# Two transformer blocks: gated dual attention, convolutional feed-forward, linear attention, SwiGLU

A Trainium2 kernel in Tile, and a series of changes to it. Each change is traced through the code, then its result is given.

One core keeps 256 tokens in transposed layout and streams the large weight matrices once, as `raw` tiles of up to 1,024 columns loaded from the `sync` queue. `weights` splits each tile that it loads into `hi` and `lo` F32R parts on ScalarE and VectorE, and TensorE sums three products per tile into PSUM banks. The modulation vectors `mod[0]` to `mod[5]` are made column by column: `mod_fetch` loads two `raw` tiles and queues them in `colq`, and `mod_reduce` later folds them into one column; after the first batches a `credit` counter in `weights` decides when the next `mod_step` is due. Attention steps wait in `bg` and are pumped between weight tiles. Activations live in 65 one-buffer slots of the `ar` pool, and Tile orders everything through tile accesses and slot releases.

## The inputs

The reference program's inputs, by name, type and shape:

~~~text
x: float32 [1, 256, 2048]
c: float32 [1, 2048]
w_ada: float32 [1, 2048, 12288]
b_ada: float32 [1, 12288]
g_mix: float32 [1, 2048]
w_in: float32 [1, 2048, 11344]
w_o_sb: float32 [1, 1024, 2048]
w_o_dsa: float32 [1, 1024, 2048]
w_out: float32 [1, 2048, 2048]
rel_bias: float32 [32, 8]
g_ffn: float32 [1, 2048]
w_gate: float32 [1, 2048, 5632]
w_up: float32 [1, 2048, 5632]
conv_w: float32 [1, 3, 5632]
conv_b: float32 [1, 5632]
w_down: float32 [1, 5632, 2048]
g_final: float32 [2048]
norm_g_2: float32 [1, 2, 2048]
gla_w_in_2: float32 [1, 2048, 6160]
gla_w_a2_2: float32 [1, 16, 1024]
gla_b_a_2: float32 [1, 1024]
gla_g_norm_2: float32 [1, 512]
gla_w_out_2: float32 [1, 2048, 2048]
pool_w_2: float32 [0, 4, 512, 512]
pool_scale_2: float32 [0, 2048]
diff_w_in_2: float32 [0, 2048, 6144]
diff_q_gain_2: float32 [0, 128]
diff_k_gain_2: float32 [0, 128]
diff_lambda_2: float32 [0, 4, 128]
diff_sub_gain_2: float32 [0, 256]
diff_w_out_2: float32 [0, 2048, 2048]
rel_bias_2: float32 [32, 16]
ffn_w_gu_2: float32 [1, 2048, 11264]
ffn_w_down_2: float32 [1, 5632, 2048]
~~~

## The kernel

This version passes the check below. Parts that the changes do not touch are left out, as marked.

~~~python
from collections import deque
from contextlib import ExitStack
import numpy as np
import concourse.bass as bass
import concourse.tile as tile
from concourse import mybir
from concourse._compat import with_exitstack
F32 = mybir.dt.float32
F32R = mybir.dt.float32r
I32 = mybir.dt.int32
AF = mybir.ActivationFunctionType
ALU = mybir.AluOpType
P = 128
S = 256
D = 2048
KD = D // P
FF = 5632
KF = FF // P
NH = 8
NIX = 16
TOPK = 64
EPS = 1e-6
NEG = -1e30
QSCALE = 128.0 ** -0.5
N_SLOTS = 65
LEVELS = (128, 64, 32, 16, 8, 4, 2, 1)
class Core:
    def __init__(self, ctx, tc, ap):
        self.tc, self.nc, self.ap = tc, tc.nc, ap
        self.wp = ctx.enter_context(tc.tile_pool(name="wp", bufs=3))
        self.cp = ctx.enter_context(tc.tile_pool(name="cp", bufs=1))
        self.sp = ctx.enter_context(tc.tile_pool(name="sp", bufs=3))
        self.ar = ctx.enter_context(tc.tile_pool(name="ar", bufs=1))
        self.dp = ctx.enter_context(tc.tile_pool(name="dp", bufs=1, space=bass.MemoryType.DRAM))
        self.ps = ctx.enter_context(tc.tile_pool(name="ps", bufs=4, space=bass.MemoryType.PSUM))
# ... lines 36 to 41 left out
        self.mark = None
        self.dso, self.sbo = [None] * NH, [None] * NH
    def alloc(self, dt=F32):
        i = self.slots.popleft()
        t = self.ar.tile([P, 512], dt, name=f"slot{i}", tag=f"slot{i}", bufs=1)
        self.held[id(t)] = (i, t)
        return t
    def big(self, dt=F32):
        return self.ar.tile([P, 2048], dt, name="big", tag="big", bufs=1)
    def free(self, *ts):
        for t in ts:
            self.slots.append(self.held.pop(id(t))[0])
    def scr(self, n):
        if n <= S:
            return self.sp.tile([P, S], F32, name="t1", tag="t1", bufs=7)
        return self.sp.tile([P, 512], F32, name="t2", tag="t2", bufs=4)[:, :n]
    def acc(self):
        return self.ps.tile([P, 2, S], F32, name="acc", tag="acc", bufs=4)
    def misc(self):
        return self.ps.tile([P, 512], F32, name="misc", tag="misc", bufs=4)
    def pump(self, n=1):
        for _ in range(n):
            if self.bg:
                self.bg.popleft()()
    def drain(self):
        while self.bg:
            self.bg.popleft()()
    def raw(self):
        return self.wp.tile([P, 1024], F32, name="raw", tag="raw", bufs=9)
    def weights(self, src, n):
        nc = self.nc
        with self.tc.high_priority(offset=120):
            raw = self.raw()
            nc.sync.dma_start(raw[:, :n], src)
            hi = self.wp.tile([P, 1024], F32R, name="hi", tag="hi", bufs=3)
            lo = self.wp.tile([P, 1024], F32R, name="lo", tag="lo", bufs=3)
            self.mark = nc.scalar.copy(hi[:, :n], raw[:, :n])
            nc.vector.tensor_sub(lo[:, :n], raw[:, :n], hi[:, :n])
        self.credit += self.rate
        if self.credit >= 1.0:
            self.credit -= 1.0
            self.mod_step()
        return hi, lo
    def dense_b(self, src, kt, hs, evac, pump=0):
        nc = self.nc
        acc = self.acc()
        k = 0
        while k < kt:
            kn = min(8, kt - k)
            hi, lo = self.weights(src[:, k * P:(k + kn) * P], kn * P)
            for j in range(kn):
                w = slice(j * P, (j + 1) * P)
                x = hs[k + j]
                nc.tensor.matmul(acc, hi[:, w], x, start=(k + j == 0), stop=False, skip_group_check=True)
                nc.tensor.matmul(acc[:, 1], lo[:, w], x[:, 0], start=False, stop=(k + j == kt - 1),
                                 skip_group_check=True)
            k += kn
            self.pump(pump)
        evac(acc)
    def mm3(self, out, hi, lo, x, first, last):
        nc = self.nc
        mm = dict(skip_group_check=True)
        nc.tensor.matmul(out, hi, x[:, 0], start=first, stop=False, **mm)
        nc.tensor.matmul(out, hi, x[:, 1], start=False, stop=False, **mm)
        nc.tensor.matmul(out, lo, x[:, 0], start=False, stop=last, **mm)
    def dense_3(self, src, kt, hs, evac, pump=0):
        acc = self.acc()[:, 0]
        for k in range(0, kt, 8):
            hi, lo = self.weights(src[:, k * P:(k + 8) * P], 1024)
            for j in range(8):
                w = slice(j * P, (j + 1) * P)
                self.mm3(acc, hi[:, w], lo[:, w], hs[k + j], k + j == 0, k + j == kt - 1)
            self.pump(pump)
        evac(acc)
    def dense_wide(self, src, kt, hs, evacs, pump=0):
        nc = self.nc
        nn = len(evacs)
        kn = 8 // nn
        accs = [self.acc() for _ in evacs]
        for k0 in range(0, kt, kn):
            hi, lo = self.weights(src[:, k0 * nn * P:(k0 + kn) * nn * P], 1024)
            for j in range(8):
                k, acc = k0 + j // nn, accs[j % nn]
                w = slice(j * P, (j + 1) * P)
                x = hs[k]
                nc.tensor.matmul(acc, hi[:, w], x, start=(k == 0), stop=False, skip_group_check=True)
                nc.tensor.matmul(acc[:, 1], lo[:, w], x[:, 0], start=False, stop=(k == kt - 1),
                                 skip_group_check=True)
            self.pump(pump)
        for acc, evac in zip(accs, evacs):
            evac(acc)
    def dense_a(self, src, hs, evac, pump=0):
        nc = self.nc
        a2 = (self.acc(), self.acc())
# ... lines 136 to 150 left out
    def evac_sum(self, out, acc, r=None, scale=1.0):
        nc = self.nc
        t = self.scr(256)
        nc.scalar.copy(t, acc[:, 1])
        nc.vector.tensor_add(out, acc[:, 0], t)
        if r is not None:
            nc.vector.scalar_tensor_tensor(out, out, scale, r, op0=ALU.mult, op1=ALU.mult)
    def put_split(self, dst, src):
        nc = self.nc
        nc.scalar.copy(dst[:, :S], src)
        nc.vector.tensor_sub(dst[:, S:], src, dst[:, :S])
    @staticmethod
    def hl(slot):
        return slot.rearrange("p (a b) -> p a b", a=2)
    def mod_fetch(self, offset=120):
        if not self.modq:
            return
        ci, j = self.modq.popleft()
        raws = []
        with self.tc.high_priority(offset=offset):
            for hf in range(2):
                raws.append(self.raw())
                self.nc.sync.dma_start(raws[-1], self.ap["w_ada"][ci * KD + j, :, hf * 1024:(hf + 1) * 1024])
        self.colq.append((ci, j, raws))
    def mod_reduce(self):
        nc = self.nc
        ci, j, raws = self.colq.popleft()
        n = ci * KD + j
        m = self.mod[ci][:, j:j + 1]
        for hf, raw in enumerate(raws):
            init = m if hf else self.vec["b_ada"][:, n:n + 1]
            nc.vector.tensor_tensor_reduce(out=raw, in0=raw, in1=self.c_act[:, hf * 1024:(hf + 1) * 1024], scale=1.0,
                                           scalar=init, op0=ALU.mult, op1=ALU.add, accum_out=m)
        return ci, j
    def mod_step(self):
        if self.colq:
            self.mod_reduce()
        self.mod_fetch()
    def stat_begin(self, two=False):
        self.st = self.alloc()
        self.st_two, self.st_n = two, 0
    def stat_add(self, x, k, g=None):
        nc = self.nc
        w = 512 if self.st_two else S
        self.sq = dst = self.st if self.st_n == 0 else self.scr(w)
        nc.scalar.activation(dst[:, :S], x, AF.Square)
        if self.st_two:
            nc.scalar.activation(dst[:, S:], x, AF.Square, scale=g[:, k:k + 1])
        if 0 < self.st_n < KD - 1:
            nc.vector.tensor_add(self.st[:, :w], self.st[:, :w], dst[:, :w])
        self.st_n += 1
        if self.st_n == KD - 2 and self.mark is not None:
            with self.tc.issue_after(self.mark.ins):
                nc.scalar.activation(self.warm, self.eps, AF.Sqrt)
    def rstd(self, out, ms, dim):
        nc = self.nc
        nc.scalar.activation(out, ms, AF.Sqrt, bias=self.eps, scale=1.0 / dim)
        nc.vector.reciprocal(out, out)
    def spread(self, out, col):
        nc = self.nc
        m = self.misc()
        dg = self.scr(256)
        for t in range(2):
            c = slice(t * P, (t + 1) * P)
            nc.vector.tensor_scalar_mul(dg[:, c], self.ident, col[:, t:t + 1])
        nc.tensor.matmul(m[:, :S], self.ones, dg, start=True, stop=True)
        nc.scalar.copy(out, m[:, :S])
    def token_sums(self, out, parts):
        for i, st in enumerate(parts):
            self.nc.tensor.matmul(out, self.ones, st, start=(i == 0), stop=(i == len(parts) - 1))
    def stat_end(self):
        nc = self.nc
        m = self.misc()
        self.rs = self.alloc()
        r1, r2 = self.rs[:, :S], self.rs[:, S:]
        if not self.st_two:
            self.token_sums(m[:, :S], (self.st[:, :S], self.sq[:, :S]))
            self.free(self.st)
            self.rstd(r1, m[:, :S], D)
            return r1
        for i, st in enumerate((self.st, self.sq)):
            for q in range(4):
                nc.tensor.matmul(m[:, q:q + 1], st[:, q * P:(q + 1) * P], self.ones[:, 0:1],
                                 start=(i == 0 and q == 0), stop=(i == 1 and q == 3), skip_group_check=True)
        self.free(self.st)
        self.rt = self.sp.tile([P, 4], F32, name="rt", tag="rt", bufs=2)
        rt = self.rt
        self.rstd(rt[:, :2], m[:, :2], D)
        nc.vector.tensor_mul(rt[:, 2:4], rt[:, :2], rt[:, :2])
        nc.vector.tensor_mul(rt[:, 2:4], rt[:, 2:4], m[:, 2:4])
        self.rstd(rt[:, 2:4], rt[:, 2:4], D)
        nc.vector.tensor_mul(rt[:, 2:4], rt[:, 2:4], rt[:, :2])
        self.spread(r2, rt[:, 2:4])
        self.spread(r1, rt[:, :2])
        return r1, r2
    def h_mod(self, x, k, rstd, g, sh):
        nc = self.nc
        u, v = self.scr(256), self.scr(256)
        gc, sc = g[:, k:k + 1], sh[:, k:k + 1]
        nc.vector.tensor_mul(u, x, rstd)
        s = self.alloc(F32R)
        nc.scalar.activation(s[:, :S], u, AF.Identity, bias=sc, scale=gc)
        nc.vector.tensor_scalar(v, u, gc, sc, op0=ALU.mult, op1=ALU.add)
        nc.vector.tensor_sub(s[:, S:], v, s[:, :S])
        return s
    def h_scaled(self, x, gc):
        nc = self.nc
        s = self.alloc(F32R)
        nc.scalar.activation(s[:, :S], x, AF.Copy, scale=gc)
        nc.vector.scalar_tensor_tensor(s[:, S:], x, gc, s[:, :S], op0=ALU.mult, op1=ALU.subtract)
        return s
    def setup(self):
        nc, ap = self.nc, self.ap
        self.ones = self.cp.tile([P, P], F32, name="ones")
        nc.vector.memset(self.ones, 1.0)
        self.eps = self.cp.tile([P, 1], F32, name="eps")
        nc.vector.memset(self.eps, EPS)
        self.warm = self.cp.tile([P, 1], F32, name="warm")
        self.mod = [self.cp.tile([P, KD], F32, name=f"mod{i}") for i in range(6)]
        self.c_act = self.big()
        nc.scalar.preload_act_table_set("silu_and_others")
        nc.sync.dma_start(self.c_act[0:1, :], ap["c"])
        self.vec = {}
        off = 0
        self.vt = self.cp.tile([P, sum(w for _, w in VECS)], F32, name="vecs")
# ... lines 276 to 278 left out
    def load_consts(self):
        nc, ap = self.nc, self.ap
        cst = self.cp.tile([P, 512], F32, name="cst")
        nc.sync.dma_start(cst, ap["cst"])
        self.ident, self.tri, self.u2, self.ut = cst[:, :128], cst[:, 128:256], cst[:, 256:512], cst[:, 256:384]
    def rel_bias(self):
        nc, ap = self.nc, self.ap
        oh = self.alloc()
        nc.sync.dma_start(oh[:32, :383], ap["onehot"])
        rb = self.cp.tile([32, NH], F32, name="rb")
        nc.sync.dma_start(rb, ap["rel_bias"])
        RP = P // NH
        g = self.dp.tile([P, NH, 383], F32, name="skew")
        rows_of = g.rearrange("p c q -> (p c q)")
        self.bias = [self.alloc() for _ in range(4)]
        def rows():
            rep = self.scr(256)[:, :P]
            nc.vector.tensor_copy(rep[:32, :].rearrange("p (h r) -> p h r", h=NH),
                                  rb.unsqueeze(2).broadcast_to([32, NH, RP]))
            m = self.misc()
            nc.tensor.matmul(m[:, :383], rep[:32, :], oh[:32, :383], start=True, stop=True)
            e = self.scr(384)
            nc.scalar.copy(e[:, :383], m[:, :383])
            nc.sync.dma_start(g, e[:, :383].unsqueeze(1).broadcast_to([P, NH, 383]))
            self.free(oh)
        def head(h):
            at = h * P * 383 + 127
            src = rows_of[at:at + P * 382].rearrange("(p q) -> p q", q=382)[:, :S]
            nc.sync.dma_start(self.bias[h // 2][:, (h % 2) * S:(h % 2 + 1) * S], src)
        return [rows] + [lambda h=h: head(h) for h in range(NH)]
    def ix_prepare(self, kw, qix):
        nc = self.nc
        self.qix, self.kw = qix, kw
        self.kdup = self.alloc()
        nc.sync.dma_start(self.kdup[64:128, :S], kw[0:64, :S])
        m = self.misc()
        self.wix = self.cp.tile([P, 2, NIX], F32, name="wix")
        for t in range(2):
            nc.tensor.transpose(m[:, t * P:(t + 1) * P], kw[:, t * P:(t + 1) * P], self.ident)
        nc.scalar.mul(self.wix, m[:, :256].rearrange("p (a b) -> p a b", a=2)[:, :, 64:64 + NIX], NIX ** -0.5)
        self.score = self.alloc()
    def ix_head(self, h):
        nc = self.nc
        lo = (h % 2) * 64
        pr = slice(lo, lo + 64)
        q = self.qix[h // 4][pr, ((h // 2) % 2) * S:((h // 2) % 2 + 1) * S]
        k = self.kdup[pr, :S] if lo else self.kw[pr, :S]
        m = self.misc()
        nc.tensor.matmul(m[:, :256], q[:, P:], k, start=True, stop=True)
        nc.tensor.matmul(m[:, 256:384], q[:, :P], k[:, :P], start=True, stop=True)
        r = self.scr(384)
        nc.scalar.activation(r, m[:, :384], AF.Relu, scale=64 ** -0.5)
        for t, c in ((1, slice(0, 256)), (0, slice(256, 384))):
            w = self.wix[:, t, h:h + 1]
            if h == 0:
                nc.vector.tensor_scalar_mul(self.score[:, c], r[:, c], w)
            else:
                nc.vector.scalar_tensor_tensor(self.score[:, c], r[:, c], w, self.score[:, c], op0=ALU.mult,
                                               op1=ALU.add)
    def ix_fill(self):
        self.nc.vector.tensor_add(self.score[:, :384], self.score[:, :384], self.cneg[:, :384])
        self.free(*self.qix, self.kw, self.kdup)
    def ix_round(self, i):
        nc = self.nc
        for c in (slice(0, 256), slice(256, 384)):
            m8 = self.sp.tile([P, 8], F32, name="m8", tag="m8", bufs=4)
            nc.vector.max(m8, self.score[:, c])
            nc.vector.match_replace(self.score[:, c], m8, self.score[:, c], -3e38)
    def ix_select(self):
        nc = self.nc
        nc.vector.tensor_scalar(self.score[:, :384], self.score[:, :384], -2e38, NEG, op0=ALU.is_gt, op1=ALU.mult)
        nc.vector.tensor_add(self.score[:, :384], self.score[:, :384], self.cneg[:, :384])
        self.free(self.cneg)
    def ds_head(self, h):
        nc = self.nc
        qk = self.dsqk[h]
        q, k = qk[:, :S], qk[:, S:]
        st = {}
        def logits():
            m = self.misc()
            nc.tensor.matmul(m[:, :256], q[:, P:], k, start=True, stop=True)
            nc.tensor.matmul(m[:, 256:384], q[:, :P], k[:, :P], start=True, stop=True)
            b = self.bias[h // 2][:, (h % 2) * S:(h % 2 + 1) * S]
            comb = self.scr(384)
            nc.vector.tensor_add(comb[:, :256], b, self.score[:, :256])
            nc.vector.tensor_add(comb[:, 256:], b[:, P:], self.score[:, 256:384])
            mx = self.sp.tile([P, 4], F32, name="mx", tag="mx", bufs=4)
            lg = self.scr(384)
            for i, c in enumerate((slice(0, 256), slice(256, 384))):
                nc.vector.tensor_tensor_reduce(out=lg[:, c], in0=m[:, c], in1=comb[:, c], scale=1.0, scalar=-3e38,
                                               op0=ALU.add, op1=ALU.max, accum_out=mx[:, i:i + 1])
            nc.vector.tensor_scalar_mul(mx[:, 0:2], mx[:, 0:2], -1.0)
            for i, c in enumerate((slice(0, 256), slice(256, 384))):
                nc.scalar.activation(lg[:, c], lg[:, c], AF.Exp, bias=mx[:, i:i + 1], accum_out=mx[:, 2 + i:3 + i])
            nc.vector.reciprocal(mx[:, 2:4], mx[:, 2:4])
            for i, c in enumerate((slice(0, 256), slice(256, 384))):
                nc.scalar.activation(lg[:, c], lg[:, c], AF.Copy, scale=mx[:, 2 + i:3 + i])
            st["p"] = lg
        def apply():
            lg = st["p"]
            m = self.misc()
            nc.tensor.transpose(m[:, 0:128], lg[:, 256:384], self.ident)
            nc.tensor.transpose(m[:, 128:256], lg[:, 0:128], self.ident)
            nc.tensor.transpose(m[:, 256:384], lg[:, 128:256], self.ident)
            pt = self.scr(384)
            nc.scalar.copy(pt, m[:, :384])
            o = self.misc()
            c = slice((h % 4) * P, (h % 4 + 1) * P)
            nc.tensor.matmul(o[:, :256], self.dsv[h // 4][0][:, c], pt[:, :256], start=True, stop=False,
                             skip_group_check=True)
            nc.tensor.matmul(o[:, 128:256], self.dsv[h // 4][1][:, c], pt[:, 256:384], start=False, stop=True,
                             skip_group_check=True)
            self.free(qk)
            self.dso[h] = self.alloc(F32R)
            self.put_split(self.dso[h], o[:, :S])
        return [logits, apply]
    def sb_group(self, heads):
        nc = self.nc
        st = {}
        def scores(h):
            q, k = self.sbqk[h][:, :S], self.sbqk[h][:, S:]
            m = self.misc()
            nc.tensor.matmul(m[:, :256], k[:, :P], q, start=True, stop=False, skip_group_check=True)
            nc.tensor.matmul(m[:, 256:384], k[:, P:], q[:, P:], start=False, stop=False, skip_group_check=True)
            e = self.scr(384)
            nc.scalar.activation(e, m[:, :384], AF.Abs)
            nc.scalar.activation(e, e, AF.Exp, scale=-1.0)
            st[h] = [m, e]
# ... lines 407 to 416 left out
        def apply(h):
# ... lines 418 to 427 left out
            self.put_split(self.sbo[h], o[:, :S])
        return ([lambda h=h: scores(h) for h in heads] + [lambda h=h: keep(h) for h in heads]
                + [lambda h=h: apply(h) for h in heads])
    def mixer(self):
        nc, ap = self.nc, self.ap
        self.setup()
        xs = [self.alloc() for _ in range(KD // 2)]
        xv = [xs[k // 2][:, (k % 2) * S:(k % 2 + 1) * S] for k in range(KD)]
        for k in range(KD // 2):
            nc.sync.dma_start(xs[k], ap["x"][k])
        nc.sync.dma_start(self.vt, ap["vecs"])
        sh1, g1 = self.mod[0], self.mod[1]
        self.modq.extend((ci, k) for k in range(KD) for ci in (1, 0))
        self.mod_fetch(0)
        self.mod_fetch(0)
        sq = [self.alloc() for _ in xs]
        for j, x in enumerate(xs):
            nc.scalar.activation(sq[j], x, AF.Square)
        for i in range(4):
            c = slice(i * 512, (i + 1) * 512)
            m = self.misc()
            nc.tensor.matmul(m, self.ones[0:1, :], self.c_act[0:1, c], start=True, stop=True)
            nc.scalar.activation(self.c_act[:, c], m, AF.Silu)
        m = self.misc()
        self.token_sums(m[:, :S], [s[:, h * S:(h + 1) * S] for s in sq for h in range(2)])
        self.free(*sq)
        self.rs = self.alloc()
        r = self.rs[:, :S]
        self.rstd(r, m[:, :S], D)
        kw = self.alloc()
        qix = [self.alloc() for _ in range(4)]
        self.dsqk = [self.alloc() for _ in range(NH)]
        self.sbqk = [self.alloc() for _ in range(NH)]
        dst = [(kw[:, :S], 1.0)] + [(qix[j // 2][:, (j % 2) * S:(j % 2 + 1) * S], 1.0) for j in range(8)]
        for qk in (self.dsqk, self.sbqk):
            for h in range(NH):
                dst += [(qk[h][:, :S], QSCALE), (qk[h][:, S:], 1.0)]
        gates = [self.alloc() for _ in range(7)]
        dst += [(g[:, S:], 1.0) for g in gates]
        hss, hs = [], []
        def column():
            ci, k = self.mod_reduce()
            if ci:
                nc.vector.scalar_tensor_tensor(g1[:, k:k + 1], g1[:, k:k + 1], 1.0, self.vec["g_mix"][:, k:k + 1],
                                               op0=ALU.add, op1=ALU.mult)
                return
            hss.append(self.h_mod(xv[k], k, r, g1, sh1))
            hs.append(self.hl(hss[-1]))
        def batch(b, k0, k1):
            banks = [self.acc().rearrange("p a b -> p (a b)") for _ in range(4)] + [self.misc() for _ in range(4)]
            for k in range(k0, k1):
                while len(hss) <= k:
                    column()
                for half in range(2):
                    hi, lo = self.weights(ap["w_in_k"][b, k, :, half * 1024:(half + 1) * 1024], 1024)
                    for j in range(8):
                        n = half * 8 + j
                        w = slice(j * P, (j + 1) * P)
                        self.mm3(banks[n // 2][:, (n % 2) * S:(n % 2 + 1) * S], hi[:, w], lo[:, w], hs[k],
                                 k == k0 and n % 2 == 0, k == k1 - 1)
                    if half == 0 and len(hss) < KD:
                        self.mod_fetch()
                if len(hss) < KD:
                    column()
            for n in range(KD):
                o, sc = dst[b * KD + n]
                a = banks[n // 2][:, (n % 2) * S:(n % 2 + 1) * S]
                if k0 == 0:
                    nc.scalar.mul(o, a, sc)
                else:
                    nc.vector.scalar_tensor_tensor(o, a, sc, o, op0=ALU.mult, op1=ALU.add)
        self.mod_fetch()
        self.mod_fetch()
        for k0, k1 in ((0, 2), (2, 7)):
            for b in range(3):
                batch(b, k0, k1)
        batch(0, 7, KD)
        with self.tc.issue_after(self.mark.ins):
            nc.scalar.preload_act_table_set("natural_log_exp_and_others")
        self.load_consts()
        self.rate = 0.28
        self.modq.extend((ci, j) for ci in (2, 4, 3, 5) for j in range(KD))
        batch(1, 7, KD)
        batch(2, 7, KD)
        self.free(self.rs, *xs)
        n_b = [0]
        def nxt():
            n_b[0] += 1
            return ap["w_in_b"][n_b[0] - 1]
        def to(o, sc=1.0):
            return lambda a: nc.scalar.mul(o, a, sc)
        self.cneg = self.alloc()
        nc.sync.dma_start(self.cneg[:, :384], ap["masks"][0])
        self.bg.append(lambda: self.ix_prepare(kw, qix))
        self.bg.extend([lambda h=h: self.ix_head(h) for h in range(NIX)])
        self.bg.append(self.ix_fill)
        self.bg.extend([lambda i=i: self.ix_round(i) for i in range(TOPK // 8)])
        self.bg.append(self.ix_select)
        self.bg.extend(self.rel_bias())
        def values(i0, pump):
            out = []
            for g in range(2):
                v = [self.alloc(), self.alloc()]
                self.dense_a(ap["w_in_a"][i0 + g], hs, lambda t, a: nc.scalar.copy(v[t], a), pump)
                out.append(v)
            return out
        self.dsv = values(0, 2)
        for h in range(NH):
            self.bg.extend(self.ds_head(h))
        self.sbm, self.sbneg = self.alloc(), self.alloc()
        nc.sync.dma_start(self.sbm[:, :384], ap["masks"][1])
        nc.sync.dma_start(self.sbneg[:, :384], ap["masks"][2])
        self.sbv = values(2, 2)
        for g in range(4):
            self.bg.extend(self.sb_group((2 * g, 2 * g + 1)))
        gates += [self.alloc() for _ in range(9)]
        for n in range(7, 2 * KD):
            o = gates[n % KD][:, S:] if n < KD else gates[n % KD][:, :S]
            self.dense_3(nxt(), KD, hs, to(o), 1)
        self.drain()
        for v in self.dsv + self.sbv:
            self.free(*v)
        self.free(self.score, *self.bias, self.sbm, self.sbneg, *hss)
        osb = [self.hl(s) for s in self.sbo]
        ods = [self.hl(s) for s in self.dso]
        for n in range(KD):
            g = gates[n][:, S:]
            def gated(a):
                with self.tc.issue_after(self.mark.ins):
                    nc.scalar.activation(g, g, AF.Tanh, scale=0.5)
                nc.vector.scalar_tensor_tensor(g, g, 1.0, a, op0=ALU.add, op1=ALU.mult)
            self.dense_3(ap["w_o_dsa"][n], NH, ods, gated)
        ms = []
        for n in range(KD):
            g, g2 = gates[n][:, :S], gates[n][:, S:]
            def merge(a):
                with self.tc.issue_after(self.mark.ins):
                    nc.scalar.activation(g, g, AF.Tanh, scale=0.5)
                nc.vector.scalar_tensor_tensor(g, g, 1.0, a, op0=ALU.add, op1=ALU.mult)
                nc.vector.tensor_add(g, g, g2)
                ms.append(self.h_scaled(g, 0.5))
            self.dense_3(ap["w_o_sb"][n], NH, osb, merge)
            self.free(gates[n])
        self.free(*self.sbo, *self.dso)
        xs = [self.alloc() for _ in range(KD // 2)]
        xv = [xs[k // 2][:, (k % 2) * S:(k % 2 + 1) * S] for k in range(KD)]
        for k in range(KD // 2):
            nc.sync.dma_start(xs[k], ap["x"][k])
        self.stat_begin()
        mh = [self.hl(s) for s in ms]
        for n in range(KD):
            if n < KD - 1:
                self.dense_b(ap["w_out"][n], KD, mh, lambda a: self.residual(xv, n, a, self.mod[2]))
                self.stat_add(xv[n], n)
                continue
            def last(a):
                with self.tc.high_priority(offset=600):
                    nc.vector.scalar_tensor_tensor(xv[n], a, self.mod[2][:, n:n + 1], xv[n], op0=ALU.mult,
                                                   op1=ALU.add)
                    self.stat_add(xv[n], n)
            self.dense_3(ap["w_out"][n], KD, mh, last)
        self.free(*ms)
        return xs, xv
    def residual(self, xv, n, acc, g=None):
        nc = self.nc
        t = self.scr(256)
        if g is None:
            nc.scalar.copy(t, acc[:, 1])
            nc.vector.tensor_add(xv[n], xv[n], acc[:, 0])
        else:
            gc = g[:, n:n + 1]
            nc.scalar.activation(t, acc[:, 1], AF.Copy, scale=gc)
            nc.vector.scalar_tensor_tensor(xv[n], acc[:, 0], gc, xv[n], op0=ALU.mult, op1=ALU.add)
        nc.vector.tensor_add(xv[n], xv[n], t)
    def hidden(self, j):
        if j < KF - 4:
            return self.alloc(F32R)
        i = j - (KF - 4)
        if i == 0:
            self.tail = self.big(F32R)
        return self.tail[:, i * 512:(i + 1) * 512]
    def ffn(self, xs, xv):
        nc, ap = self.nc, self.ap
        while len(self.modq) >= KD:
            self.mod_step()
        self.rate = KD / (4.0 * (KF - 6))
        sh2, g2, gt2 = self.mod[3], self.mod[4], self.mod[5]
        nc.vector.scalar_tensor_tensor(g2, g2, 1.0, self.vec["g_ffn"], op0=ALU.add, op1=ALU.mult)
        r = self.stat_end()
        hss = [self.h_mod(xv[k], k, r, g2, sh2) for k in range(KD)]
        self.free(self.rs)
        hs = [self.hl(s) for s in hss]
        cw, cb = self.vec["conv_w"], self.vec["conv_b"]
        hid = []
        def unit(j):
            t = self.scr(512)
            a, y = t[:, :S], t[:, S:]
            def gate(acc):
                self.evac_sum(a, acc)
                nc.vector.tensor_scalar(y, a, cw[:, 2 * KF + j:2 * KF + j + 1], cb[:, j:j + 1], op0=ALU.mult,
                                        op1=ALU.add)
                for d in (1, 2):
                    w = cw[:, (2 - d) * KF + j:(2 - d) * KF + j + 1]
                    nc.vector.scalar_tensor_tensor(y[:, d:], a[:, :S - d], w, y[:, d:], op0=ALU.mult, op1=ALU.add)
                nc.scalar.activation(y, y, AF.Silu)
            def up(acc):
                self.evac_sum(a, acc)
                nc.vector.tensor_mul(a, a, y)
                s = self.hidden(j)
                self.put_split(s, a)
                hid.append(s)
            return [gate, up]
        self.dense_wide(ap["w_gu1_k"], KD, hs, unit(0) + unit(1))
        for j in range(2, KF):
            for i, ev in enumerate(unit(j)):
                self.dense_b(ap["w_gu1"][2 * (j - 2) + i], KD, hs, ev)
        self.free(*hss)
        hh = [self.hl(s) for s in hid]
        gf, gn = self.vec["g_final"], self.vec["norm_g"]
        g3 = self.cp.tile([P, KD], F32, name="g3")
        nc.vector.tensor_mul(g3, gf, gn[:, :KD])
        self.stat_begin(two=True)
        self.hss = []
        for n in range(KD):
            self.dense_b(ap["w_down"][n], KF, hh, lambda a: self.residual(xv, n, a, gt2))
            self.hss.append(self.h_scaled(xv[n], g3[:, n:n + 1]))
            self.stat_add(xv[n], n, gf)
        self.free(*hid[:KF - 4])
    def gla(self, xs, xv):
# ... lines 657 to 664 left out
        def alr_out(a):
            self.evac_sum(alr[:, :S], a, r)
            nc.vector.memset(alr[32:33, :S], 1.0)
            for k in range(KD):
                nc.vector.scalar_tensor_tensor(xv[k], xv[k], gf[:, k:k + 1], r1, op0=ALU.mult, op1=ALU.mult)
# ... lines 670 to 678 left out
        def decay_abs(i, t):
            m = self.misc()
            nc.tensor.matmul(m, alr[:33, t * P:(t + 1) * P], wa2[i][:33], start=True, stop=True)
            e = la[i][t]
            nc.scalar.activation(e, m, AF.Abs)
            nc.scalar.activation(e, e, AF.Exp, scale=-1.0)
            hold.append((m, e))
        def decay_log():
            for m, e in hold:
                nc.scalar.activation(e, e, AF.Ln, bias=1.0)
                nc.vector.scalar_tensor_tensor(e, m, 0.0, e, op0=ALU.min, op1=ALU.subtract)
            self.free(alr, *wa2)
        def cums(h):
            m = self.misc()
            for d in range(2):
                o = m[:, d * S:(d + 1) * S]
                i, c = h // 2, slice((h % 2) * 256 + d * P, (h % 2) * 256 + (d + 1) * P)
                nc.tensor.matmul(o, la[i][0][:, c], self.u2, start=(d == 0), stop=False, skip_group_check=True)
                nc.tensor.matmul(o[:, P:], la[i][1][:, c], self.ut, start=False, stop=(d == 1),
                                 skip_group_check=True)
            nc.scalar.mul(bt[h], m, 1.0 / 16.0)
# ... lines 700 to 702 left out
        gm = self.cp.tile([P, 7 * 64], I32, name="gm")
# ... lines 704 to 721 left out
            def vw(s):
                return s.rearrange("p (n two m) -> p n two m", two=2, m=sz)
# ... lines 724 to 771 left out
        gno = self.cp.tile([P, 4], F32, name="gno")
        nc.vector.tensor_scalar_mul(gno, self.vec["gla_g"], 0.5)
        on = [self.alloc() for _ in range(8)]
        def out_head(h):
# ... lines 776 to 792 left out
            ro = self.sp.tile([P, 2], F32, name="ro", tag="ro", bufs=2)
# ... lines 794 to 803 left out
        def silu(u, a):
            t = self.scr(256)
            self.evac_sum(u, a, r)
            nc.scalar.activation(t, u, AF.Tanh, scale=0.5)
            nc.vector.scalar_tensor_tensor(u, t, 1.0, u, op0=ALU.add, op1=ALU.mult)
        def gated(n, u):
            nc.vector.tensor_mul(u, u, on[n // 2][:, (n % 2) * S:(n % 2 + 1) * S])
            s = self.alloc(F32R)
            self.put_split(s, u)
            oss.append(s)
        def both(n, a):
            u = self.scr(256)
            silu(u, a)
            gated(n, u)
        early = [self.alloc(), self.alloc()]
        ev = [early[n // 2][:, (n % 2) * S:(n % 2 + 1) * S] for n in range(4)]
        for n in range(4):
            self.dense_b(wb[17 + n], KD, hs, lambda a: silu(ev[n], a), 1)
        self.drain()
        for n in range(4):
            gated(n, ev[n])
        self.free(*early)
        for n in range(4, KD):
            self.dense_b(wb[17 + n], KD, hs, lambda a: both(n, a))
        self.free(*on, *att, *hss, self.rs)
        for v in vs:
            self.free(*v)
        oh = [self.hl(s) for s in oss]
        self.stat_begin()
        self.hss = []
        gn = self.vec["norm_g"]
        for n in range(KD):
            self.dense_b(ap["gla_w_out"][n], KD, oh, lambda a: self.residual(xv, n, a))
            self.hss.append(self.h_scaled(xv[n], gn[:, KD + n:KD + n + 1]))
            self.stat_add(xv[n], n)
        self.free(*oss)
    def swiglu(self, xs, xv):
        nc, ap = self.nc, self.ap
        r = self.stat_end()
        hss = self.hss
        hs = [self.hl(s) for s in hss]
        hid = []
        for j in range(KF):
            a_ = self.scr(512)
            a, y = a_[:, :S], a_[:, S:]
            def gate(acc):
                self.evac_sum(y, acc, r)
                nc.scalar.activation(y, y, AF.Silu)
                nc.vector.tensor_mul(y, y, r)
            self.dense_b(ap["w_gu"][2 * j], KD, hs, gate)
            def up(acc):
                self.evac_sum(a, acc)
                nc.vector.tensor_mul(a, a, y)
                s = self.hidden(j)
                self.put_split(s, a)
                hid.append(s)
            self.dense_b(ap["w_gu"][2 * j + 1], KD, hs, up)
        self.free(*hss, self.rs)
        hh = [self.hl(s) for s in hid]
        for n in range(KD):
            def out(a):
                self.residual(xv, n, a)
                nc.sync.dma_start(ap["out"][n], xv[n])
            self.dense_b(ap["w_dn"][n], KF, hh, out)
        self.free(*hid[:KF - 4])
VECS = [("b_ada", 6 * KD), ("g_mix", KD), ("g_ffn", KD), ("g_final", KD), ("norm_g", 2 * KD), ("conv_w", 3 * KF),
        ("conv_b", KF), ("gla_g", 4)]
@with_exitstack
def tile_blocks(ctx: ExitStack, tc: tile.TileContext, ap):
    core = Core(ctx, tc, ap)
    xs, xv = core.mixer()
    core.ffn(xs, xv)
    core.gla(xs, xv)
    core.swiglu(xs, xv)
def _btiles(w):
    k, n = w.shape
    return np.ascontiguousarray(w.reshape(k // P, P, n // P, P).transpose(2, 1, 0, 3)).reshape(n // P, P, k)
def _atiles(w):
    k, n = w.shape
    return np.ascontiguousarray(w.reshape(k // P, P, n // 512, 512).transpose(2, 1, 0, 3)).reshape(n // 512, P, -1)
def _cols(v):
    v = np.asarray(v, np.float32).reshape(-1)
    return v.reshape(-1, P).T
def _bucket(n):
    n = np.maximum(n, 0)
    nf = np.maximum(n, 1).astype(np.float32)
    large = 16 + (np.log(nf / np.float32(16)) / np.float32(np.log(8.0)) * np.float32(16)).astype(np.int32)
    return np.where(n < 16, n, np.minimum(large, 31))
def _constants():
# ... lines 893 to 896 left out
    upper = (i[:, None] <= i[None, :]).astype(f)
    ones = np.ones((P, P), f)
    zero = np.zeros((P, P), f)
    cst = np.concatenate([eye, tri, upper, ones], 1)
    later = np.where(i[None, :] > i[:, None], f(NEG), f(0))
    strict = (i[:, None] < i[None, :]).astype(f)
    masks = np.stack([
        np.concatenate([zero, later, later], 1),
        np.concatenate([-strict, -ones, -strict], 1),
        np.concatenate([np.where(strict > 0, f(0), f(NEG)), zero, np.where(strict > 0, f(0), f(NEG))], 1),
    ]).astype(f)
# ... lines 908 to 913 left out
def _layout(q):
# ... lines 915 to 919 left out
    def pairs(a, b):
        return np.stack([a.reshape(D, -1, P), b.reshape(D, -1, P)], 2).reshape(D, -1)
    def heads(a, b, m):
        return np.stack([a.reshape(D, -1, m), b.reshape(D, -1, m)], 2).reshape(D, -1)
    cst, masks, onehot, gm = _constants()
    wi = np.concatenate([k_ix, w_ix, pad, q_ix, pairs(q_ds, k_ds), pairs(q_sb, k_sb), g_ds, g_sb], 1)
    gu1 = pairs(f["w_gate"][0], f["w_up"][0])
    vecs = {"b_ada": f["b_ada"][0], "g_mix": f["g_mix"][0], "g_ffn": f["g_ffn"][0], "g_final": f["g_final"],
            "norm_g": f["norm_g_2"][0], "conv_w": f["conv_w"][0], "conv_b": f["conv_b"][0],
# ... lines 929 to 934 left out
    return {
        "x": np.ascontiguousarray(f["x"][0].T).reshape(KD // 2, 2, P, S).transpose(0, 2, 1, 3).reshape(KD // 2, P, 2 * S),
        "c": f["c"],
        "cst": cst, "masks": masks, "onehot": onehot, "gla_masks": gm,
        "rel_bias": f["rel_bias"],
        "vecs": np.ascontiguousarray(np.concatenate([_cols(vecs[n]) for n, _ in VECS], 1)),
        "w_ada": np.ascontiguousarray(f["w_ada"][0].T).reshape(96, P, D),
        "w_in_k": np.ascontiguousarray(wi[:, :6144].reshape(KD, P, 3, 2048).transpose(2, 0, 1, 3)),
        "w_in_b": _btiles(wi[:, 6144:]),
        "w_in_a": _atiles(np.concatenate([v_ds, v_sb], 1)),
        "w_o_sb": _btiles(f["w_o_sb"][0]), "w_o_dsa": _btiles(f["w_o_dsa"][0]), "w_out": _btiles(f["w_out"][0]),
        "w_gu1_k": np.ascontiguousarray(gu1[:, :512].reshape(KD, P, 512).transpose(1, 0, 2)).reshape(P, KD * 512),
        "w_gu1": _btiles(gu1[:, 512:]), "w_down": _btiles(f["w_down"][0]),
        "gla_b": _btiles(np.concatenate([ga, np.zeros((D, 112), np.float32), heads(gq, gk, 256), gr], 1)),
        "gla_v": _atiles(gv), "gla_a2": a2, "gla_w_out": _btiles(f["gla_w_out_2"][0]),
        "w_gu": _btiles(pairs(gu[:, :FF], gu[:, FF:])), "w_dn": _btiles(f["ffn_w_down_2"][0]),
    }
def kernel(**inputs):
    import concourse.bacc as bacc
    from concourse.bass_utils import run_bass_kernel_spmd
    lay = _layout(inputs)
    nc = bacc.Bacc("TRN2", target_bir_lowering=False, num_devices=1, dynamic_dma_scratch_size=1024)
    arrays, ap = {}, {}
    for n, a in lay.items():
        a = np.ascontiguousarray(a)
        arrays["in_" + n] = a
        ap[n] = nc.dram_tensor("in_" + n, a.shape, mybir.dt.from_np(a.dtype), kind="ExternalInput").ap()
    ap["out"] = nc.dram_tensor("out_y", (KD, P, S), F32, kind="ExternalOutput").ap()
    with tile.TileContext(nc) as tc:
        tile_blocks(tc, ap)
    r = run_bass_kernel_spmd(nc, [arrays], core_ids=[0])
    y = np.asarray(r.results[0]["out_y"]).reshape(D, S)
    return np.ascontiguousarray(y.T).reshape(1, S, D)
~~~

## The check

Each version is built for the chip and then run in the instruction-level simulator with its race detector on. The run must end, and the outputs must be finite and agree with the reference within bounds. A version can fail by a data race (a PSUM bank conflict among them), a semaphore race, a deadlock, NaN or inf, wrong values, a read of memory that it has not written, or a refusal by the build. The simulator fills memory that was never written with NaN and refuses most reads of bytes that still belong to an earlier tile. Tile gives a tile its slot at its first write; tiles of one tag take their slots in the order in which the code first writes them, while other ready work may be reordered; a deadlock over slots is found when the kernel is built.

## Change 1, to the kernel above

~~~diff
--- before.py
+++ after.py
@@ -67,7 +67,7 @@
         while self.bg:
             self.bg.popleft()()
     def raw(self):
-        return self.wp.tile([P, 1024], F32, name="raw", tag="raw", bufs=9)
+        return self.wp.tile([P, 1024], F32, name="raw", tag="raw", bufs=7)
     def weights(self, src, n):
         nc = self.nc
         with self.tc.high_priority(offset=120):
~~~

The change lowers the number of slots behind the `raw` tag from nine to seven. Two things are to be checked: whether every `raw` pair waiting in `colq` is released by a `mod_reduce` that depends on no later `raw` tile, and whether each `raw` tile that `weights` writes finds a slot whose earlier readers can all finish first.

`mod_fetch` writes two `raw` tiles per column. Four calls come before the first `batch`, so four pairs, eight tiles, meet seven slots and the eighth load waits for the first pair. That pair's `mod_reduce` reads its own two tiles, `self.c_act` and `self.vec["b_ada"]`, and writes one column of `mod[1]`; `c_act` comes from `ap["c"]` through `misc` banks. No later `raw` tile is involved, so the reduce can run ahead of the blocked load.

From then on, until `hss` is full, each `k` fetches one column and pops at least one, and `mod_step` pops before it fetches. The loop `while len(self.modq) >= KD` leaves at least 49 of 64 columns fetched and one queued, so all 48 of `mod[2]`, `mod[4]` and `mod[3]` precede the reads in `ffn`. No earlier reader holds a reduce back.

A tile in `weights` has two readers, the copy to `hi` and the subtraction to `lo`. Their slots are released by matmuls on `hs` entries built from columns popped earlier in the code. Every wait therefore points at an earlier `raw` tile, and seven slots suffice.

Verdict: it passes the check.

Result: the version passed the check.

## Change 2, to the kernel above

~~~diff
--- before.py
+++ after.py
@@ -77,10 +77,10 @@
             lo = self.wp.tile([P, 1024], F32R, name="lo", tag="lo", bufs=3)
             self.mark = nc.scalar.copy(hi[:, :n], raw[:, :n])
             nc.vector.tensor_sub(lo[:, :n], raw[:, :n], hi[:, :n])
-        self.credit += self.rate
+        self.credit += self.rate; self.NW = getattr(self,"NW",0)+1
         if self.credit >= 1.0:
             self.credit -= 1.0
-            self.mod_step()
+            print("W",self.NW,len(self.modq)); self.mod_step()
         return hi, lo
     def dense_b(self, src, kt, hs, evac, pump=0):
         nc = self.nc
@@ -485,7 +485,7 @@
                         w = slice(j * P, (j + 1) * P)
                         self.mm3(banks[n // 2][:, (n % 2) * S:(n % 2 + 1) * S], hi[:, w], lo[:, w], hs[k],
                                  k == k0 and n % 2 == 0, k == k1 - 1)
-                    if half == 0 and len(hss) < KD:
+                    if half == 0:
                         self.mod_fetch()
                 if len(hss) < KD:
                     column()
@@ -505,7 +505,7 @@
         with self.tc.issue_after(self.mark.ins):
             nc.scalar.preload_act_table_set("natural_log_exp_and_others")
         self.load_consts()
-        self.rate = 0.28
+        self.rate = 0.27
         self.modq.extend((ci, j) for ci in (2, 4, 3, 5) for j in range(KD))
         batch(1, 7, KD)
         batch(2, 7, KD)
@@ -573,7 +573,8 @@
         xv = [xs[k // 2][:, (k % 2) * S:(k % 2 + 1) * S] for k in range(KD)]
         for k in range(KD // 2):
             nc.sync.dma_start(xs[k], ap["x"][k])
-        self.stat_begin()
+        self.rate = 0.27 if len(self.modq) > KD else 0.0
+        print("stat",self.NW,len(self.modq)); self.stat_begin()
         mh = [self.hl(s) for s in ms]
         for n in range(KD):
             if n < KD - 1:
@@ -609,11 +610,11 @@
     def ffn(self, xs, xv):
         nc, ap = self.nc, self.ap
         while len(self.modq) >= KD:
-            self.mod_step()
+            print("W",self.NW,len(self.modq)); self.mod_step()
         self.rate = KD / (4.0 * (KF - 6))
         sh2, g2, gt2 = self.mod[3], self.mod[4], self.mod[5]
         nc.vector.scalar_tensor_tensor(g2, g2, 1.0, self.vec["g_ffn"], op0=ALU.add, op1=ALU.mult)
-        r = self.stat_end()
+        print("end",self.NW); r = self.stat_end()
         hss = [self.h_mod(xv[k], k, r, g2, sh2) for k in range(KD)]
         self.free(self.rs)
         hs = [self.hl(s) for s in hss]
@@ -829,7 +830,7 @@
         for v in vs:
             self.free(*v)
         oh = [self.hl(s) for s in oss]
-        self.stat_begin()
+        print("stat",self.NW,len(self.modq)); self.stat_begin()
         self.hss = []
         gn = self.vec["norm_g"]
         for n in range(KD):
@@ -839,7 +840,7 @@
         self.free(*oss)
     def swiglu(self, xs, xv):
         nc, ap = self.nc, self.ap
-        r = self.stat_end()
+        print("end",self.NW); r = self.stat_end()
         hss = self.hss
         hs = [self.hl(s) for s in hss]
         hid = []
~~~

The change drops the `len(hss) < KD` condition on `mod_fetch` in `batch`, sets `rate` to 0.27, sets it again before `stat_begin`, and adds prints. Two things are to be checked: whether `raw` tiles queued in `colq` can be released without waiting on later `raw` tiles, and whether every column of `mod[4]` and `mod[3]` has been through `mod_reduce` before `ffn` reads it.

Once `hss` is full, `modq` receives 64 columns in the order `mod[2]`, `mod[4]`, `mod[3]`, `mod[5]`. The last two batches now make 18 bare `mod_fetch` calls without a `column`, and `mod_step` pops one and fetches one, so `colq` stays 18 pairs deep. A reduce needs only its own pair, so it can run early, unless code before it touches its column.

Up to `stat_begin`, `weights` runs 36 + 32 + 50 + 32 = 150 times, 40 steps at 0.27. Then 58 columns are fetched, 40 reduced, `modq` holds 6, `rate` becomes 0.0 and the `ffn` loop never runs. Columns 8 to 15 of `mod[3]` are reduced after `h_mod` reads `sh`.

The reduce of column 8 must follow that read, which needs `stat_end`, which needs the `w_out` tiles. Columns 8 to 11 hold eight `raw` slots and half of column 12 the ninth; its other half waits in `mod_fetch`, ahead of every `w_out` tile. The blocked gate matmuls keep the `hss` slots that the `x` reload wants. The circle is closed. Reading unwritten `mod[3]` columns is a second fault, but the build stops first.

Verdict: it deadlocks.

Result: the version deadlocked.

~~~text
DeadlockException: Deadlock detected!
Tile slot45_7776 (needed by I-7784, InstDMACopy from kernel.py::575) is waiting for a slot of tag 'slot45' (without tag= or offset=, a tile's tag is its name) of pool 'ar' (bufs=1); all of that tag's slots are held by slot45_212.
Tile slot46_7777 (needed by I-7785, InstDMACopy from kernel.py::575) is waiting for a slot of tag 'slot46' (without tag= or offset=, a tile's tag is its name) of pool 'ar' (bufs=1); all of that tag's slots are held by slot46_288.
Tile slot47_7778 (needed by I-7786, InstDMACopy from kernel.py::575) is waiting for a slot of tag 'slot47' (without tag= or offset=, a tile's tag is its name) of pool 'ar' (bufs=1); all of that tag's slots are held by slot47_452.
[cut]
~~~

## Change 3, to the kernel above

~~~diff
--- before.py
+++ after.py
@@ -77,10 +77,10 @@
             lo = self.wp.tile([P, 1024], F32R, name="lo", tag="lo", bufs=3)
             self.mark = nc.scalar.copy(hi[:, :n], raw[:, :n])
             nc.vector.tensor_sub(lo[:, :n], raw[:, :n], hi[:, :n])
-        self.credit += self.rate
+        self.credit += self.rate; self.NW = getattr(self,"NW",0)+1
         if self.credit >= 1.0:
             self.credit -= 1.0
-            self.mod_step()
+            print("W",self.NW,len(self.modq)); self.mod_step()
         return hi, lo
     def dense_b(self, src, kt, hs, evac, pump=0):
         nc = self.nc
@@ -485,7 +485,7 @@
                         w = slice(j * P, (j + 1) * P)
                         self.mm3(banks[n // 2][:, (n % 2) * S:(n % 2 + 1) * S], hi[:, w], lo[:, w], hs[k],
                                  k == k0 and n % 2 == 0, k == k1 - 1)
-                    if half == 0 and len(hss) < KD:
+                    if half == 0:
                         self.mod_fetch()
                 if len(hss) < KD:
                     column()
@@ -505,7 +505,7 @@
         with self.tc.issue_after(self.mark.ins):
             nc.scalar.preload_act_table_set("natural_log_exp_and_others")
         self.load_consts()
-        self.rate = 0.28
+        self.rate = 0.27
         self.modq.extend((ci, j) for ci in (2, 4, 3, 5) for j in range(KD))
         batch(1, 7, KD)
         batch(2, 7, KD)
@@ -573,7 +573,7 @@
         xv = [xs[k // 2][:, (k % 2) * S:(k % 2 + 1) * S] for k in range(KD)]
         for k in range(KD // 2):
             nc.sync.dma_start(xs[k], ap["x"][k])
-        self.stat_begin()
+        print("stat",self.NW,len(self.modq)); self.stat_begin()
         mh = [self.hl(s) for s in ms]
         for n in range(KD):
             if n < KD - 1:
@@ -608,12 +608,12 @@
         return self.tail[:, i * 512:(i + 1) * 512]
     def ffn(self, xs, xv):
         nc, ap = self.nc, self.ap
-        while len(self.modq) >= KD:
-            self.mod_step()
+        while len(self.modq) > KD:
+            print("W",self.NW,len(self.modq)); self.mod_step()
         self.rate = KD / (4.0 * (KF - 6))
         sh2, g2, gt2 = self.mod[3], self.mod[4], self.mod[5]
         nc.vector.scalar_tensor_tensor(g2, g2, 1.0, self.vec["g_ffn"], op0=ALU.add, op1=ALU.mult)
-        r = self.stat_end()
+        print("end",self.NW); r = self.stat_end()
         hss = [self.h_mod(xv[k], k, r, g2, sh2) for k in range(KD)]
         self.free(self.rs)
         hs = [self.hl(s) for s in hss]
@@ -829,7 +829,7 @@
         for v in vs:
             self.free(*v)
         oh = [self.hl(s) for s in oss]
-        self.stat_begin()
+        print("stat",self.NW,len(self.modq)); self.stat_begin()
         self.hss = []
         gn = self.vec["norm_g"]
         for n in range(KD):
@@ -839,7 +839,7 @@
         self.free(*oss)
     def swiglu(self, xs, xv):
         nc, ap = self.nc, self.ap
-        r = self.stat_end()
+        print("end",self.NW); r = self.stat_end()
         hss = self.hss
         hs = [self.hl(s) for s in hss]
         hid = []
~~~

The change drops the `len(hss) < KD` condition on `mod_fetch` in `batch`, sets `rate` to 0.27, makes the `ffn` loop test `> KD`, and adds prints. Two things are to be checked: whether every column of `mod[4]` and `mod[3]` is reduced before `ffn` reads it, and whether the `raw` tiles queued in `colq` can be released without waiting on later `raw` tiles.

From the point where `rate` becomes 0.27, `weights` runs 36 times in two batches, 32 for `w_in_a`, 50 for the gates, 32 for `w_o_dsa` and `w_o_sb` and 32 for `w_out`: 182 calls, 49.14 of credit, 49 steps. The 18 bare `mod_fetch` calls put a pair in `colq` before the first step, so each of the 49 steps reduces. That covers the 48 columns of `mod[2]`, `mod[4]` and `mod[3]` before `ffn`. All 64 are fetched by step 46, so the `> KD` loop finds `modq` empty.

`colq` grows to 18 pairs while nine slots take four. A reduce reads its own pair, `c_act` and `b_ada`, and writes one column. `mod[2]` is first read in the `w_out` residuals, after 41 steps; `mod[4]` and `mod[3]` in `ffn`, after 49. The 15 columns left belong to `mod[5]`; 176 calls at 16/152 give 18 steps before `w_down` reads `gt2`. No column has a reader ahead of its reduce, so each pair can be reduced once loaded and frees two slots for the next load.

Verdict: it passes the check.

Result: the version passed the check.

## Change 4, on top of change 3

~~~diff
--- before.py
+++ after.py
@@ -485,7 +485,7 @@
                         w = slice(j * P, (j + 1) * P)
                         self.mm3(banks[n // 2][:, (n % 2) * S:(n % 2 + 1) * S], hi[:, w], lo[:, w], hs[k],
                                  k == k0 and n % 2 == 0, k == k1 - 1)
-                    if half == 0:
+                    if half == 0 and len(hss) < KD:
                         self.mod_fetch()
                 if len(hss) < KD:
                     column()
@@ -573,6 +573,7 @@
         xv = [xs[k // 2][:, (k % 2) * S:(k % 2 + 1) * S] for k in range(KD)]
         for k in range(KD // 2):
             nc.sync.dma_start(xs[k], ap["x"][k])
+        self.rate = 0.27 if len(self.modq) > KD else 0.0
         print("stat",self.NW,len(self.modq)); self.stat_begin()
         mh = [self.hl(s) for s in ms]
         for n in range(KD):
~~~

The change restores the `len(hss) < KD` condition on `mod_fetch` in `batch` and sets `rate` from the length of `modq` before `stat_begin`. Two things are to be checked: whether the `mod_step` calls up to `ffn` reduce every column of `mod[4]` and `mod[3]` before they are read, and whether every column of `mod[5]` is reduced before the `w_down` residuals read it.

With the condition back, the first 32 columns are fetched and popped by `batch(0, 7, KD)`, and `colq` is empty when the 64 others enter `modq`. The first `mod_step` therefore only fetches; every later one reduces, then fetches. Up to `stat_begin`, `weights` runs 36 + 32 + 50 + 32 = 150 times, which is 40 steps at 0.27. `modq` then holds 24, more than 16, so `rate` stays 0.27. The 32 calls of `w_out` bring the total to 182 and the credit to 49.14: 49 fetches and 48 reduces. The 48th is the last column of `mod[3]`, popped in the last `weights` call of `w_out`, which precedes `ffn` in the code. The `> KD` loop sees 15 and does nothing.

For `mod[5]`, one pair waits in `colq` and 15 columns in `modq`, so 16 steps finish it. `dense_wide` makes 8 `weights` calls and the 42 remaining units make four each, 176 in all; at 16/152 these earn 18 steps. Every `mod[5]` column is therefore reduced before the first `w_down` residual reads `gt2`.

Verdict: it passes the check.

Result: the version passed the check.

## Change 5, to the kernel above

~~~diff
--- before.py
+++ after.py
@@ -287,25 +287,20 @@
         nc.sync.dma_start(oh[:32, :383], ap["onehot"])
         rb = self.cp.tile([32, NH], F32, name="rb")
         nc.sync.dma_start(rb, ap["rel_bias"])
-        RP = P // NH
-        g = self.dp.tile([P, NH, 383], F32, name="skew")
-        rows_of = g.rearrange("p c q -> (p c q)")
+        g = self.dp.tile([NH, 383], F32, name="skew")
         self.bias = [self.alloc() for _ in range(4)]
         def rows():
-            rep = self.scr(256)[:, :P]
-            nc.vector.tensor_copy(rep[:32, :].rearrange("p (h r) -> p h r", h=NH),
-                                  rb.unsqueeze(2).broadcast_to([32, NH, RP]))
             m = self.misc()
-            nc.tensor.matmul(m[:, :383], rep[:32, :], oh[:32, :383], start=True, stop=True)
+            nc.tensor.matmul(m[:NH, :383], rb, oh[:32, :383], start=True, stop=True)
             e = self.scr(384)
-            nc.scalar.copy(e[:, :383], m[:, :383])
-            nc.sync.dma_start(g, e[:, :383].unsqueeze(1).broadcast_to([P, NH, 383]))
+            nc.scalar.copy(e[:NH, :383], m[:NH, :383])
+            nc.sync.dma_start(g, e[:NH, :383])
             self.free(oh)
-        def head(h):
-            at = h * P * 383 + 127
-            src = rows_of[at:at + P * 382].rearrange("(p q) -> p q", q=382)[:, :S]
-            nc.sync.dma_start(self.bias[h // 2][:, (h % 2) * S:(h % 2 + 1) * S], src)
-        return [rows] + [lambda h=h: head(h) for h in range(NH)]
+        def heads(i):
+            row = g[2 * i]
+            src = bass.AP(row.tensor, row.offset, [[1, P], [383, 2], [1, S]])
+            nc.sync.dma_start(self.hl(self.bias[i]), src)
+        return [rows] + [lambda i=i: heads(i) for i in range(4)]
     def ix_prepare(self, kw, qix):
         nc = self.nc
         self.qix, self.kw = qix, kw
@@ -485,7 +480,7 @@
                         w = slice(j * P, (j + 1) * P)
                         self.mm3(banks[n // 2][:, (n % 2) * S:(n % 2 + 1) * S], hi[:, w], lo[:, w], hs[k],
                                  k == k0 and n % 2 == 0, k == k1 - 1)
-                    if half == 0 and len(hss) < KD:
+                    if half == 0:
                         self.mod_fetch()
                 if len(hss) < KD:
                     column()
@@ -505,7 +500,7 @@
         with self.tc.issue_after(self.mark.ins):
             nc.scalar.preload_act_table_set("natural_log_exp_and_others")
         self.load_consts()
-        self.rate = 0.28
+        self.rate = 0.27
         self.modq.extend((ci, j) for ci in (2, 4, 3, 5) for j in range(KD))
         batch(1, 7, KD)
         batch(2, 7, KD)
@@ -557,6 +552,7 @@
                     nc.scalar.activation(g, g, AF.Tanh, scale=0.5)
                 nc.vector.scalar_tensor_tensor(g, g, 1.0, a, op0=ALU.add, op1=ALU.mult)
             self.dense_3(ap["w_o_dsa"][n], NH, ods, gated)
+        self.rate = 0.0
         ms = []
         for n in range(KD):
             g, g2 = gates[n][:, :S], gates[n][:, S:]
@@ -573,6 +569,7 @@
         xv = [xs[k // 2][:, (k % 2) * S:(k % 2 + 1) * S] for k in range(KD)]
         for k in range(KD // 2):
             nc.sync.dma_start(xs[k], ap["x"][k])
+        self.rate = 0.2 if len(self.modq) > KD else 0.0
         self.stat_begin()
         mh = [self.hl(s) for s in ms]
         for n in range(KD):
@@ -608,8 +605,8 @@
         return self.tail[:, i * 512:(i + 1) * 512]
     def ffn(self, xs, xv):
         nc, ap = self.nc, self.ap
-        while len(self.modq) >= KD:
-            self.mod_step()
+        while len(self.modq) > KD or self.colq:
+            self.mod_reduce() if len(self.modq) <= KD else self.mod_step()
         self.rate = KD / (4.0 * (KF - 6))
         sh2, g2, gt2 = self.mod[3], self.mod[4], self.mod[5]
         nc.vector.scalar_tensor_tensor(g2, g2, 1.0, self.vec["g_ffn"], op0=ALU.add, op1=ALU.mult)
~~~

The change stores `skew` once per head, loads `bias` through a hand-built access pattern, and alters the `mod_fetch` condition, the `rate` settings and the `ffn` loop. Two things are to be checked: whether `heads` gives each partition the same elements of its row as the replicated layout gave, and whether every column of `mod[4]` and `mod[3]` is reduced before `ffn` reads it.

In the replicated layout each head owns 16 partitions of `e`, each stored 8 times: 128 equal rows of 383 elements. `head` starts at 127 and steps 382 per partition, so partition `p` reads row `p`, column 127 + s − p. The new `g` has one row per head, and `[[1, P], [383, 2], [1, S]]` starts at column 0, so partition `p` reads column p + s. Partition 0 begins at element 0 where it had 127; partition 127 begins at 127 where it had 0. The largest offset, 127 + 383 + 255 = 765, lies inside two rows, so nothing refuses the load. The one-hot input is unchanged, so the partition order is mirrored: the bias follows the sum of query and key positions, not their difference.

The `ffn` loop ends only when `modq` holds at most 16 and `colq` is empty. At least 48 columns are then fetched and all of them reduced, so `mod[4]` and `mod[3]` are complete before the reads.

What decides is the load. Every `logits` step adds the mirrored `b` to its scores, and the softmax weights of all eight heads come out finite but wrong.

Verdict: it gives wrong values.

Result: the version gave wrong values.

~~~text
output 0 (1, 256, 2048): relative error 4.251e-02 (under 2e-2 is asked for); farthest at (0, 14, 1206): 1.8887600898742676 for 0.9540627598762512
~~~

## Change 6, to the kernel above

~~~diff
--- before.py
+++ after.py
@@ -287,25 +287,20 @@
         nc.sync.dma_start(oh[:32, :383], ap["onehot"])
         rb = self.cp.tile([32, NH], F32, name="rb")
         nc.sync.dma_start(rb, ap["rel_bias"])
-        RP = P // NH
-        g = self.dp.tile([P, NH, 383], F32, name="skew")
-        rows_of = g.rearrange("p c q -> (p c q)")
+        g = self.dp.tile([NH, 383], F32, name="skew")
         self.bias = [self.alloc() for _ in range(4)]
         def rows():
-            rep = self.scr(256)[:, :P]
-            nc.vector.tensor_copy(rep[:32, :].rearrange("p (h r) -> p h r", h=NH),
-                                  rb.unsqueeze(2).broadcast_to([32, NH, RP]))
             m = self.misc()
-            nc.tensor.matmul(m[:, :383], rep[:32, :], oh[:32, :383], start=True, stop=True)
+            nc.tensor.matmul(m[:NH, :383], rb, oh[:32, :383], start=True, stop=True)
             e = self.scr(384)
-            nc.scalar.copy(e[:, :383], m[:, :383])
-            nc.sync.dma_start(g, e[:, :383].unsqueeze(1).broadcast_to([P, NH, 383]))
+            nc.scalar.copy(e[:NH, :383], m[:NH, :383])
+            nc.sync.dma_start(g, e[:NH, :383])
             self.free(oh)
-        def head(h):
-            at = h * P * 383 + 127
-            src = rows_of[at:at + P * 382].rearrange("(p q) -> p q", q=382)[:, :S]
-            nc.sync.dma_start(self.bias[h // 2][:, (h % 2) * S:(h % 2 + 1) * S], src)
-        return [rows] + [lambda h=h: head(h) for h in range(NH)]
+        def heads(i):
+            row = g[2 * i]
+            src = bass.AP(row.tensor, row.offset + 127, [[-1, P], [383, 2], [1, S]])
+            nc.sync.dma_start(self.hl(self.bias[i]), src)
+        return [rows] + [lambda i=i: heads(i) for i in range(4)]
     def ix_prepare(self, kw, qix):
         nc = self.nc
         self.qix, self.kw = qix, kw
@@ -485,7 +480,7 @@
                         w = slice(j * P, (j + 1) * P)
                         self.mm3(banks[n // 2][:, (n % 2) * S:(n % 2 + 1) * S], hi[:, w], lo[:, w], hs[k],
                                  k == k0 and n % 2 == 0, k == k1 - 1)
-                    if half == 0 and len(hss) < KD:
+                    if half == 0:
                         self.mod_fetch()
                 if len(hss) < KD:
                     column()
@@ -505,7 +500,7 @@
         with self.tc.issue_after(self.mark.ins):
             nc.scalar.preload_act_table_set("natural_log_exp_and_others")
         self.load_consts()
-        self.rate = 0.28
+        self.rate = 0.27
         self.modq.extend((ci, j) for ci in (2, 4, 3, 5) for j in range(KD))
         batch(1, 7, KD)
         batch(2, 7, KD)
@@ -557,6 +552,7 @@
                     nc.scalar.activation(g, g, AF.Tanh, scale=0.5)
                 nc.vector.scalar_tensor_tensor(g, g, 1.0, a, op0=ALU.add, op1=ALU.mult)
             self.dense_3(ap["w_o_dsa"][n], NH, ods, gated)
+        self.rate = 0.0
         ms = []
         for n in range(KD):
             g, g2 = gates[n][:, :S], gates[n][:, S:]
@@ -573,6 +569,7 @@
         xv = [xs[k // 2][:, (k % 2) * S:(k % 2 + 1) * S] for k in range(KD)]
         for k in range(KD // 2):
             nc.sync.dma_start(xs[k], ap["x"][k])
+        self.rate = 0.2 if len(self.modq) > KD else 0.0
         self.stat_begin()
         mh = [self.hl(s) for s in ms]
         for n in range(KD):
~~~

The change stores `skew` once per head, loads `bias` through a hand-built access pattern with a negative partition step, and alters the `mod_fetch` condition and the `rate` settings. Two things are to be checked: whether `heads` gives each partition the same elements as the replicated layout gave, and whether every column of `mod[4]` and `mod[3]` is reduced before `ffn` reads it.

In the replicated layout partition `p` of `head` reads column 127 + s − p of its head. The new pattern starts at `row.offset + 127` and steps −1 per partition, 383 per head and 1 per column: column 127 − p + s again, from 0 to 382. The elements that it names are the same.

The last two batches make 18 bare `mod_fetch` calls, and each `mod_step` pops one and fetches one. Up to the end of `w_o_dsa`, `weights` runs 36 + 32 + 50 + 16 = 134 times, 36 steps at 0.27. Then 54 columns are fetched, `modq` holds 10, `rate` is 0.0 through `w_out`, and the `>= KD` loop never runs. Only 36 are reduced, so columns 4 to 15 of `mod[3]` come after `h_mod` reads `sh`.

The reduce of column 4 must follow that read; the read needs `stat_end`, hence the `w_out` tiles. Columns 4 to 7 hold eight of nine `raw` slots and half of column 8 the ninth. Its other half waits in `mod_fetch`, ahead of every `w_out` tile, and the stalled gates keep the `hss` slots from the `x` reload. The circle is closed. The unwritten `mod[3]` columns would also be read, but the build ends first.

Verdict: it deadlocks.

Result: the version deadlocked.

~~~text
DeadlockException: Deadlock detected!
Tile slot45_7746 (needed by I-7754, InstDMACopy from kernel.py::571) is waiting for a slot of tag 'slot45' (without tag= or offset=, a tile's tag is its name) of pool 'ar' (bufs=1); all of that tag's slots are held by slot45_212.
Tile slot46_7747 (needed by I-7755, InstDMACopy from kernel.py::571) is waiting for a slot of tag 'slot46' (without tag= or offset=, a tile's tag is its name) of pool 'ar' (bufs=1); all of that tag's slots are held by slot46_288.
Tile slot47_7748 (needed by I-7756, InstDMACopy from kernel.py::571) is waiting for a slot of tag 'slot47' (without tag= or offset=, a tile's tag is its name) of pool 'ar' (bufs=1); all of that tag's slots are held by slot47_452.
[cut]
~~~
